# A change to a kernel

A Trainium2 kernel in raw Bass. Each change is traced through the code before it is run; then its result is given, and at the end why.

## The inputs

From the reference program:

~~~python
D_MODEL = 2048
BATCH = 1
SEQ = 256
DEPTH = 1
DEC_BATCH = 8
DEC_SEQ = 4
PAST_LEN = 2048
PAGE_SIZE = 128
N_MEM = 256
D_MIX = D_MODEL
D_A = D_MIX // 4
D_B = D_MIX // 4
D_C = D_MIX // 2
CONV_A_WIDTH = 31
S5_GROUP = 16
S5_GROUPS = D_B // S5_GROUP
S5_STATE = 64
SSD_HEAD_DIM = 64
SSD_HEADS = D_C // SSD_HEAD_DIM
SSD_GROUPS = 2
SSD_HPG = SSD_HEADS // SSD_GROUPS
SSD_STATE = 128
SSD_CONV_WIDTH = 4
SSD_CHUNK = 128
D_XBC = D_C + 2 * SSD_GROUPS * SSD_STATE
D_IN = 2 * D_A + D_B + D_C + D_XBC + SSD_HEADS
IN_SPLITS = (D_A, 2 * D_A, 2 * D_A + D_B, 2 * D_A + D_B + D_C, 2 * D_A + D_B + D_C + D_XBC)
XA_HEADS = 4
XA_HEAD_DIM = D_MODEL // XA_HEADS
D_FF = 5504
FFN_CONV_WIDTH = 3
EPS = 1e-6
kernel_name = "hymba_style_conv_s5_ssd_hybrid_step"
~~~

The reference program's inputs, by name, type and shape:

~~~text
x_prompt: float32 [1, 256, 2048]
x_sample: float32 [8, 4, 2048]
mem_prompt: float32 [1, 256, 2048]
cache_mem_k: float32 [1, 8, 256, 4, 512]
cache_mem_v: float32 [1, 8, 256, 4, 512]
state_conv_a: float32 [1, 8, 30, 512]
state_s5_re: float32 [1, 8, 32, 64]
state_s5_im: float32 [1, 8, 32, 64]
state_conv_c: float32 [1, 8, 3, 1536]
state_ssd: float32 [1, 8, 16, 64, 128]
state_ffn_conv: float32 [1, 8, 2, 5504]
norm_mix_w: float32 [1, 2048]
w_in: float32 [1, 2048, 4112]
conv_a_w: float32 [1, 31, 512]
conv_a_b: float32 [1, 512]
ln_a_w: float32 [1, 512]
ln_a_b: float32 [1, 512]
s5_lam_re: float32 [1, 32, 64]
s5_lam_im: float32 [1, 32, 64]
s5_log_dt: float32 [1, 32]
s5_b_re: float32 [1, 32, 64, 16]
s5_b_im: float32 [1, 32, 64, 16]
s5_c_re: float32 [1, 32, 16, 64]
s5_c_im: float32 [1, 32, 16, 64]
s5_d: float32 [1, 512]
s5_glu_w: float32 [1, 512, 512]
s5_glu_b: float32 [1, 512]
conv_c_w: float32 [1, 4, 1536]
conv_c_b: float32 [1, 1536]
ssd_dt_bias: float32 [1, 16]
ssd_a_log: float32 [1, 16]
ssd_d: float32 [1, 16]
ssd_norm_w: float32 [1, 1024]
w_out: float32 [1, 2048, 2048]
norm_xa_w: float32 [1, 2048]
norm_mem_w: float32 [1, 2048]
xa_wq: float32 [1, 2048, 2048]
xa_wk: float32 [1, 2048, 2048]
xa_wv: float32 [1, 2048, 2048]
xa_wo: float32 [1, 2048, 2048]
norm_ffn_w: float32 [1, 2048]
ffn_w_gate: float32 [1, 2048, 5504]
ffn_w_up: float32 [1, 2048, 5504]
ffn_conv_w: float32 [1, 3, 5504]
ffn_conv_b: float32 [1, 5504]
ffn_w_down: float32 [1, 5504, 2048]
final_norm_w: float32 [2048]
~~~

## The kernel

This version passes the check below. Parts that the changes do not touch are left out, as marked.

~~~python
import math
from contextlib import ExitStack
import concourse.bass as bass
from concourse import mybir
F32 = mybir.dt.float32
F32R = mybir.dt.float32r
ALU = mybir.AluOpType
ACT = mybir.ActivationFunctionType
AX = mybir.AxisListType
P = 128
D = 2048
KT = D // P
NP, NB, NL = 256, 8, 4
NS = NB * NL
T = NP + NS
GW = 512
GM = GW // P
# ... lines 18 to 23 left out
WC, HC = 4, 3
# ... lines 25 to 30 left out
XH, XD = 4, 512
NM = 256
MT = NM // P
FF = 5504
FT = FF // P
EPS = 1e-6
# ... lines 37 to 43 left out
SERIES = {
# ... lines 45 to 49 left out
    "act_sample": (("kc_hi", 64), ("v_hi", 32)),
    "dve_sample": (("kc_lo", 64), ("v_lo", 32)),
    "dve_setup": (("s5_arg", 2), ("theta", 1), ("bc_padded", 4), ("dt_read", 1), ("dt_dve", 3),
                  ("dt_rows", 1), ("u_done", 8), ("conv_a", 4), ("conv_c_taps", 12)),
# ... lines 54 to 60 stand in the diff
PLACE = {}
for series, kinds in SERIES.items():
    before = 0
# ... lines 64 to 74 left out
    def link(self, ins):
        self.step(ins)
        self.sync()
def hymba_step(nc, I, O):
    ctx = ExitStack()
    sems = {}
    def S(name):
        name = PLACE.get(name, (name, 0))[0]
        if name not in sems:
            sems[name] = ctx.enter_context(nc.semaphore(name))
        return sems[name]
    def at(name, count):
        return S(name), count + PLACE.get(name, (name, 0))[1]
    def alloc(stack, name, shape, dt=F32):
        return stack.enter_context(nc.sbuf_tensor(name, shape, dt))
    with ctx:
        def sb(name, shape, dt=F32):
            return alloc(ctx, name, shape, dt)
        ident = sb("ident", [P, P])
        ones = sb("ones", [P, P])
# ... lines 95 to 102 left out
        xT = sb("xT", [P, KT, T])
        ssq = sb("ssq", [P, T])
        sqt = sb("sqt", [P, T])
        rstd = sb("rstd", [P, T])
        hbuf = sb("hbuf", [P, 2, T])
        raw = sb("raw", [P, 4, 1024])
        msum = sb("msum", [P, 6])
        xsum = sb("xsum", [P, 2, 3])
        pairs = sb("pairs", [P, 2])
        gcol_b = sb("gcol_b", [P, 4])
        def col(base):
            return prm[:, base:base + 1]
        C_MIX, C_XA, C_MEM, C_FFN, C_FIN, C_CAB, C_LNW, C_LNB, C_S5D, C_GLB, C_SNW, C_CCB = \
# ... lines 116 to 214 left out
        whi = sb("whi", [P, 2, 1024], F32R)
        wlo = sb("wlo", [P, 2, 1024], F32R)
        lev = ExitStack()
        qT = alloc(lev, "qT", [P, KT, T])
        kv = alloc(lev, "kv", [P, 2, MT, D])
        kc_hi = alloc(lev, "kc_hi", [P, 2, 4, NM], F32R)
        kc_lo = alloc(lev, "kc_lo", [P, 2, 4, NM], F32R)
# ... lines 222 to 244 left out
        lev.close()
        lev = ExitStack()
# ... lines 247 to 252 stand in the diff
        def vsplit(ap, n):
            return ap.rearrange("p (a b) -> p a b", a=n)
        def up_sample(t):
            return v3(up[:, t, UP:UP + NB * US], US)
# ... lines 257 to 260 left out
        NA = 8 * 8
        NKV = 8 * 8
        NS_B = NA + NKV
        G_OUT, G_Q, G_O, G_FF = 0, 4, 8, 12
        FPAIRS = FF // GW
        FTAIL = (FF - FPAIRS * GW) // P
# ... lines 267 to 273 stand in the diff
        def ssd_at(y, first):
            j, r = divmod(y - first, SSD_STEP)
            return j if r == 0 and 0 <= j < YT else None
        w_in = I["w_in"][0]
# ... lines 278 to 283 left out
        def wait_raw(eng, fill, slot):
            eng.wait_ge(*at(f"raw_loaded{slot}", 16 * (fill + 1)))
# ... lines 286 to 294 left out
        def wait_used_B(eng, g, r):
            if r < 0:
                g, r = g - 1, r + 8
            if isinstance(g, int) and g < 0:
                return
            if r < 7:
                eng.wait_ge(*at("b_slab", 7 * g + (r + 1)))
            elif isinstance(g, int) and g >= NG_B - 2:
                eng.wait_ge(*at("b_acc", 4 * (NG_B - 2) + FTAIL * (g - NG_B + 3)))
            else:
                eng.wait_ge(*at("b_acc", 4 * g + 4))
# ... lines 306 to 313 left out
        def _(sp):
# ... lines 315 to 335 left out
            for g, cg_ in enumerate(GORDER):
                for s in range(8):
                    sl = 8 * g + s
                    wait_used_A(sp, sl - 4)
# ... lines 340 to 343 left out
                if g == 4:
                    sp.wait_ge(*at("s5_prod", 2 * SJ))
# ... lines 346 to 350 left out
            for g in range(8):
                w = I["xa_wk"][0] if g < 4 else I["xa_wv"][0]
                for s in range(8):
                    sl = NA + 8 * g + s
# ... lines 355 to 362 stand in the diff
                        sp.wait_ge(*at("w_lo", 8 * g + (s - 3)))
                    sp.dma_start(slab_dst(s % 4, width), slab_src(w, s, c0, width))\
                      .then_inc(S(f"raw_loaded{s % 4}"), 16)
            def four_groups(w, g0):
                loop(sp, 4, lambda i: split_group(w, g0 + i, i * GW))
# ... lines 368 to 388 stand in the diff
                split_group(I["ffn_w_up"][0], G_FF + 1 + 2 * i, i * GW)
            loop(sp, FPAIRS, gate_up)
            split_group(I["ffn_w_gate"][0], G_FF + 2 * FPAIRS, FPAIRS * GW, FTAIL * P)
            split_group(I["ffn_w_up"][0], G_FF + 1 + 2 * FPAIRS, FPAIRS * GW, FTAIL * P)
            wd = I["ffn_w_down"][0].rearrange("(f p) n -> f p n", p=P)
            for half in range(2):
                c0 = half * DG * P
                def down(f, j):
                    sp.wait_ge(*at("w_lo", NB_DOWN + half * FT + f - 3))
                    slot = (NB_DOWN + half * FT + j) % 4
                    src = wd[f, :, c0:c0 + DG * P] if isinstance(f, int) \
                        else wd[bass.ds(f, 1), :, c0:c0 + DG * P].rearrange("a p n -> p (a n)")
                    sp.dma_start(raw[:, slot, :], src).then_inc(S(f"raw_loaded{slot}"), 16)
                def four(i):
                    for j in range(4):
                        down(4 * i + j, j)
# ... lines 405 to 410 stand in the diff
        def _(pool):
            me = Own(pool, S("pool_step"))
            me.step(pool.memset(ident[:, :], 0.0))
            me.step(pool.memset(ones[:, :], 1.0))
# ... lines 415 to 420 left out
            me.step(pool.affine_select(out=ident[:, :], in_=ident[:, :], compare_op=ALU.not_equal, fill=1.0,
                                       base=0, pattern=[[-1, P]], channel_multiplier=1))
            me.step(pool.affine_select(out=negmask[:, :], in_=negmask[:, :], compare_op=ALU.is_ge, fill=-1e30,
                                       base=0, pattern=[[1, P]], channel_multiplier=-1))
            vneg = v3(negs[:, :], NL)
            me.step(pool.affine_select(out=vneg, in_=vneg, compare_op=ALU.is_ge, fill=-1e30,
                                       base=0, pattern=[[NL, NB], [1, NL]], channel_multiplier=-1))
            me.step(pool.affine_select(out=g4[:, :], in_=g4[:, :], compare_op=ALU.is_ge, fill=0.0,
                                       base=0, pattern=[[-32, 4]], channel_multiplier=1))
# ... lines 430 to 433 left out
            me.step(pool.affine_select(out=vneg, in_=vneg, compare_op=ALU.is_ge, fill=-1e30,
                                       base=0, pattern=[[-NL, NB], [0, NL]], channel_multiplier=1))
            me.step(pool.affine_select(out=g4[:, :], in_=g4[:, :], compare_op=ALU.is_ge, fill=0.0,
                                       base=15, pattern=[[32, 4]], channel_multiplier=-1))
            pool.memset(bpad[:, :, :, :], 0.0).then_inc(S("consts"), 1)
# ... lines 439 to 450 stand in the diff
            for h in range(XH):
                rows_h = bmask[NS * h:NS * (h + 1), :]
                me.link(pool.affine_select(out=rows_h, in_=rows_h, compare_op=ALU.is_ge, fill=0.0,
                                           base=0, pattern=[[-NL, NB]], channel_multiplier=1))
                me.link(pool.affine_select(out=rows_h, in_=rows_h, compare_op=ALU.is_ge, fill=0.0,
                                           base=NL - 1, pattern=[[NL, NB]], channel_multiplier=-1))
# ... lines 457 to 485 left out
            for j in range(YT):
                pool.wait_ge(*at("gated", j + 1))
                dst = ssq if j < 4 else sqt
                me.link(pool.tensor_tensor(hbuf[:, 1, :], zs[:, j, :], zs[:, j, :], ALU.mult))
                q = pool.tensor_tensor(dst[:, :], dst[:, :], hbuf[:, 1, :], ALU.add)
                if j % 4 == 3:
                    q.then_inc(S("gate_sq"), 1)
# ... lines 493 to 499 stand in the diff
                    pool.wait_ge(*at("sum_mm", n + 1))
                me.link(pool.memset(ssq[:, :], 0.0))
                if n == 2:
                    def pair(i, mt=GM):
                        for m in range(mt):
                            pool.wait_ge(*at("silu", 4 * i + m + 1))
                            pool.tensor_tensor(cg[:, m, :], cg[:, m, :], rstd[:, :], ALU.mult)\
# ... lines 507 to 513 stand in the diff
                        pool.memset(pad[:, :, :, :].bitcast(F32), 0.0).then_inc(S("pads"), 1)
                    pool.wait_ge(*at("pv", 8))
# ... lines 516 to 521 stand in the diff
                return pe.matmul(out, lhsT=l, rhs=r, start=start, stop=stop)
            pe.wait_ge(*at("consts", 1))
            pe.wait_ge(*at("x_loaded", 48))
            for k in range(KT):
# ... lines 526 to 530 left out
                pe.transpose(bk[:, NP:T], xtok[0:NS, 2, k * P:(k + 1) * P], ident[0:NS, 0:NS]).then_inc(S("s0_t"), 1)
# ... lines 532 to 535 left out
            pe.transpose(B[0][:, 224:348], rows[0:124, 2, :], ident[0:124, 0:124]).then_inc(S("s0_t"), 1)
            pe.wait_ge(*at("norm_r", 2))
# ... lines 538 to 540 left out
            q.then_inc(S("sum_mm"), 1)
# ... lines 542 to 595 left out
            def export(r):
# ... lines 597 to 607 left out
                else:
# ... lines 609 to 614 left out
                    for t in range(4):
# ... lines 616 to 618 left out
                        else:
                            c0 = (4 * (r - 1) + t) * NB * HC
# ... lines 621 to 634 left out
            def hook_in(x):
# ... lines 636 to 667 left out
                if x == 10:
                    pe.wait_ge(*at("s0_turned", 25))
                    pe.wait_ge(*at("in_read", 4))
                    for r in range(4):
                        for i in range(2):
                            for jt in range(4):
                                l, row = s5_lhs(i, 4 * jt + r)
                                c0 = (4 * i + jt) * NS
# ... lines 676 to 780 left out
            def k_turn(g):
                for i in range(2):
# ... lines 783 to 785 left out
                    for d in range(2):
                        for t in range(MT):
                            c0 = g * GW + (2 * i + d) * P
# ... lines 789 to 877 left out
            def split_group(g, bank0, bank_free, ready, width=GW, between=None):
                for s in range(8):
                    pe.wait_ge(*at("w_lo", 8 * g + (s + 1)))
                    for m in range(width // P):
                        if s == 0:
                            bank_free(m)
                        for kk in range(2):
                            if m == 0:
                                ready(2 * s + kk)
                            k = 2 * s + kk
                            q = split_mm(B[bank0 + m][:, 0:T], s % 2, kk * width + m * P, hhi[:, k, :], hlo[:, k, :],
                                         s == 0 and kk == 0, s == 7 and kk == 1)
                        if s == 7:
                            q.then_inc(S("b_acc"), 1)
                    if s < 7:
                        q.then_inc(S("b_slab"), 1)
                    if between:
                        between(s)
            def never(_):
                pass
            def four_groups(g0, before, read, ready, between=None):
                split_group(g0, 0, before, ready, between=between)
                with pe.Fori(1, 3) as i:
                    split_group(g0 + i, 0, lambda m: pe.wait_ge(*at(read, 4 * i + (m - 3))), never)
                split_group(g0 + 3, 4, never, never)
# ... lines 903 to 914 left out
            four_groups(G_OUT, before_out, "x_out", ready_cat)
            four_groups(G_Q, lambda m: pe.wait_ge(*at("x_out", 9 + m)), "q_read",
                        lambda k: pe.wait_ge(*at("hxa", k + 1)), mean_square(1))
# ... lines 918 to 926 left out
            def p_turn(n):
                pe.wait_ge(*at("p_norm", n + 1))
                if n >= 2:
                    pe.wait_ge(*at("pT", n - 1))
                for t in range(MT):
                    q = pe.transpose(B[2 + n % 2][:, t * P:(t + 1) * P], pr[:, n % 2, t * P:(t + 1) * P], ident[:, :])
                q.then_inc(S("p_t"), 1)
            def p_values(n):
                h, l = divmod(n, 2)
                pe.wait_ge(*at("pT", n + 1))
                if n >= 2:
                    pe.wait_ge(*at("o_lo", n - 1))
                for d in range(4):
                    for t in range(MT):
                        c0 = (4 * h + d) * P
                        q = mm(B[4 + n % 2][:, d * P:(d + 1) * P], vtok[:, t, c0:c0 + P], pT[:, n % 2, t, :],
                               t == 0, t == MT - 1)
                q.then_inc(S("pv"), 1)
# ... lines 945 to 951 stand in the diff
                    for d in range(2):
                        for t in range(MT):
                            c0 = (4 * h + 2 * i + d) * P
                            q = pe.transpose(B[4 + 2 * (u % 2) + i][:, d * NM + t * P:d * NM + (t + 1) * P],
                                             kv[:, b % 2, t, c0:c0 + P], ident[:, :])
                    q.then_inc(S("kc_t"), 1)
            def sample_scores(u):
                b, h = divmod(u, XH)
                pe.wait_ge(*at("kc_lo", 2 * u + 2))
                if h == 0 and b >= 2:
                    pe.wait_ge(*at("s_kept", b - 1))
                for d in range(4):
                    k = 4 * h + d
                    q = padded_mm(B[b % 2][:, 0:NM], (qs_hi[:, k, :, :], qs_lo[:, k, :, :]),
                                  (kc_hi[:, u % 2, d, :], kc_lo[:, u % 2, d, :]), k == 0, k == KT - 1)
                q.then_inc(S("s_scores"), 1)
            def padded_mm(out, left, right, first, last):
                left = [x.rearrange("p h t -> p (h t)") for x in left]
                pe.matmul(out, lhsT=left[0], rhs=right[0], start=first, stop=False)
# ... lines 971 to 981 stand in the diff
            for u in range(NB * XH + 1):
                if u < NB * XH:
# ... lines 984 to 992 left out
            for b in range(NB):
                for h in range(XH):
                    n = XH * b + h
                    pe.wait_ge(*at("v_lo", n + 1))
# ... lines 997 to 1005 stand in the diff
            for d in range(4):
                q = pe.transpose(B[4][:, d * P:(d + 1) * P], osum[:, d * P:(d + 1) * P], ident[:, :])
# ... lines 1008 to 1010 left out
            def ff_columns(s):
# ... lines 1012 to 1017 left out
                for r in range(2):
                    lo, hi_ = (0, 32) if r == 0 else (32, FT)
# ... lines 1020 to 1023 left out
            four_groups(G_O, never, "x_o", lambda k: ready_o(k) if k == 0 else None, ff_columns)
            def before_up(m):
                pe.wait_ge(*at("ff_cols", 3))
                pe.wait_ge(*at("norm_v", 3))
            split_group(G_FF, 0, lambda m: pe.wait_ge(*at("x_o", 9 + m)), lambda k: pe.wait_ge(*at("hffn", k + 1)),
                        between=mean_square(2))
# ... lines 1030 to 1034 left out
            split_group(G_FF + 1 + 2 * FPAIRS, 4, lambda m: pe.wait_ge(*at("act", 4 * FPAIRS + m - 3)), never, FTAIL * P)
            pe.wait_ge(*at("act", FT))
# ... lines 1037 to 1043 left out
            for half in range(2):
                base = half * FT
                def down(f, j, first, last):
                    pe.wait_ge(*at("w_lo", NB_DOWN + base + f + 1))
                    pe.wait_ge(*at("a_lo", base + f + 1))
                    slot = (NB_DOWN + base + j) % 2
                    for m in range(DG):
                        if first and half == 1:
                            pe.wait_ge(*at("x_down", m + 1))
# ... lines 1053 to 1056 left out
                with pe.Fori(1, FT // 4) as i:
                    for j in range(4):
                        down(4 * i + j, j, False, False)
                for j in range(FT % 4):
# ... lines 1061 to 1080 stand in the diff
            me = Own(sc_, S("act_step"))
            def row_load(dst, src):
                sc_.dma_start(dst, src).then_inc(S("rows_loaded"), 16)
            def tiles(ap):
# ... lines 1085 to 1098 left out
            sc_.dma_start(hcol[:, 0:1], I["ssd_a_log"][0].unsqueeze(1)).then_inc(S("hcol_loaded"), 16)
            sc_.dma_start(hcol[:, 1:2], I["ssd_dt_bias"][0].unsqueeze(1)).then_inc(S("hcol_loaded"), 16)
            sc_.wait_ge(*at("x_loaded", 48))
            for t in range(3):
                w = P if t < 2 else NS
                a(hT[:, :, :].rearrange("p a b -> p (a b)")[0:w, 0:D], xtok[0:w, t, :], ACT.Square,
                  accum_out=xsum[0:w, 0, t:t + 1]).then_inc(S("x_sq"), 1)
# ... lines 1106 to 1224 left out
            for t in range(4):
                sc_.wait_ge(*at("centred", t + 1))
                a(th[:, t, :], va[:, t, :], ACT.Square).then_inc(S("conf_sq"), 1)
            in_evac(7)
            for k in range(KT):
                sc_.wait_ge(*at("mem_t", k // 2 + 1))
                a(memT[:, k, :], B[(6, 7, 2, 3)[(k // 2) % 4]][:, (k % 2) * NM:(k % 2 + 1) * NM], ACT.Copy,
                  scale=col(C_MEM + k)).then_inc(S("memT"), 1)
            sc_.wait_ge(*at("conf_read", 1))
            a(rstd[:, :], rstd[:, :], ACT.Sqrt).then_inc(S("conf_s"), 1)
            for t in range(4):
                sc_.wait_ge(*at("conf_scaled", t + 1))
                a(va[:, t, :], va[:, t, :], ACT.Silu, bias=col(C_LNB + t)).then_inc(S("conf_silu"), 1)
            for t in range(4):
                sc_.wait_ge(*at("conf_silu", t + 1))
                a(hhi[:, t, :], va[:, t, :], ACT.Copy).then_inc(S("cat_a_hi"), 1)
# ... lines 1241 to 1247 left out
            sc_.wait_ge(*at("st_s5", 64))
            sc_.wait_ge(*at("st_conv_a", 32))
# ... lines 1250 to 1255 stand in the diff
                if g >= 4:
                    sc_.wait_ge(*at("k_t", 2 * (g - 4) + 2))
                for t in range(MT):
                    sc_.wait_ge(*at("kv_acc", 2 * g + t + 1))
                    a(vtok[:, t, (g % 4) * GW:(g % 4 + 1) * GW], B[t][:, :], ACT.Copy).then_inc(S("kv_read"), 1)
                for t in range(MT):
                    sc_.wait_ge(*at("kv_read", 2 * g + t + 1))
                    sc_.dma_start((O["p_mem_k"] if g < 4 else O["p_mem_v"])[0, 0][t * P:(t + 1) * P, g % 4, :],
                                  vtok[:, t, (g % 4) * GW:(g % 4 + 1) * GW]).then_inc(S("st_kv"), 16)
# ... lines 1265 to 1269 left out
            def ssd_a(j):
                if 0 < j < YT - 1:
                    sc_.wait_ge(*at(f"st_ssd{(j - 1) % 2}", 16 * ((j - 1) // 2 + 1)))
# ... lines 1273 to 1285 left out
                for i in range(2):
# ... lines 1287 to 1289 left out
                    a(s0T[:, 4 * i:4 * i + 4, :], v3(B[6 + i][:, :], P), ACT.Copy).then_inc(S("s0_T"), 1)
            def ssd_b(j):
                sc_.wait_ge(*at("upd_read", 2 * j + 2))
                sc_.dma_start(s0_dst[j], s0[:, j % 2, :, :]).then_inc(S(f"st_ssd{j % 2}"), 16)
            for y in range(NKV):
# ... lines 1295 to 1308 left out
                if y == GATE_AT:
                    for g in range(2):
# ... lines 1311 to 1327 stand in the diff
            def groups_1_to_3(g0, after_slab):
                with sc_.Fori(1, 3) as i:
                    for s in range(8):
                        split(g0 + i, s)
# ... lines 1332 to 1334 left out
            def h_hi(w_col, x_name, k):
                sc_.wait_ge(*at(x_name, k + 1))
                a(hhi[:, k, :], xT[:, k, :], ACT.Copy, scale=col(w_col + k)).then_inc(S("h_hi"), 1)
# ... lines 1338 to 1343 left out
            def first_group_after_norm(n, g, w_col, x_name):
                split(g, 0)
                split(g, 1)
                for k in range(12, KT):
                    h_hi(w_col, x_name, k)
# ... lines 1349 to 1355 stand in the diff
            groups_1_to_3(G_Q, lambda s: None)
            SCALE = 1.0 / math.sqrt(XD)
            for n in range(8 + 1):
# ... lines 1359 to 1364 left out
                if n >= 1:
# ... lines 1366 to 1370 left out
                    a(pT[:, o % 2, :, :], v3(B[2 + o % 2][:, 0:NM], P), ACT.Copy).then_inc(S("pT"), 1)
# ... lines 1372 to 1375 left out
            for h in range(XH):
                a(qs_hi[:, 4 * h:4 * h + 4, h, :], qT[:, 4 * h:4 * h + 4, NP:T], ACT.Copy).then_inc(S("qs_hi"), 1)
            for u in range(NB * XH):
                for i in range(2):
# ... lines 1380 to 1382 left out
                    a(kc_hi[:, u % 2, 2 * i:2 * i + 2, :], v3(B[4 + 2 * (u % 2) + i][:, :], NM), ACT.Copy)\
                        .then_inc(S("kc_hi"), 1)
# ... lines 1385 to 1388 left out
            sc_.wait_ge(*at("pads", 4))
            for h in range(XH):
# ... lines 1391 to 1402 stand in the diff
            sc_.wait_ge(*at("os_t", 1))
            a(hhi[:, :, NP:T].rearrange("p (h d) t -> p h d t", d=4),
              B[4][:, :].rearrange("p (d h t) -> p h d t", d=4, h=XH), ACT.Copy).then_inc(S("os_hi"), 1)
# ... lines 1406 to 1408 left out
            sc_.dma_start(frow[0:3 * FT - 86, 1, :], cw[86:3 * FT, :]).then_inc(S("ff_rows"), 16)
            sc_.dma_start(frow[3 * FT - 86:86, 1, :], tiles(I["ffn_conv_b"][0])).then_inc(S("ff_rows"), 16)
# ... lines 1411 to 1419 left out
            def affine(i, m):
# ... lines 1421 to 1424 left out
                a(cg[:, m, :], gs[:, m, :], ACT.Identity, scale=pcol(2, f), bias=pcol(3, f)).then_inc(S("aff"), 1)
                a(spad[:, m, :, 2:2 + NL], vsplit(gs[:, m, NP:T], NB), ACT.Copy).then_inc(S("aff"), 1)
# ... lines 1427 to 1451 left out
            for r in range(11):
                w = P * (min(4 * r + 4, FT) - 4 * r)
                sc_.wait_ge(*at("fx_t", r + 1))
                a(fx(r)[:, 0:w], B[r % 8][0:18, 0:w], ACT.Copy).then_inc(S("fx_read"), 1)
            sc_.wait_ge(*at("fx_read", 11))
            for room, f0, nf in ((kT, 0, 4096), (vtok, 4096, FF - 4096)):
                rows_ = room[:, :, :].rearrange("p a b -> p (a b)")
                sc_.dma_start(O["p_ffn_conv"][0, 0][:, f0:f0 + nf], rows_[0:2, 0:nf]).then_inc(S("st_ffn"), 16)
                sc_.dma_start(O["s_ffn_conv"][0].rearrange("b r n -> (b r) n")[:, f0:f0 + nf],
                              rows_[2:18, 0:nf]).then_inc(S("st_ffn"), 16)
            for half in range(2):
                base = half * FT
                def down(f, j, turn):
                    n = NB_DOWN + base + j
                    slot = n % 2
                    wait_raw(sc_, (NS_B + n) // 4 + turn, n % 4)
                    if half == 0 and isinstance(f, int) and f < 2:
                        wait_used_B(sc_, NG_B - 1, 6 + f)
                    else:
                        sc_.wait_ge(*at("d_slab", base + f - 1))
                    a(whi[:, slot, :], raw[:, n % 4, :], ACT.Copy).then_inc(S("w_hi"), 1)
                    a(ahi[:, slot, :], one(act, f), ACT.Copy).then_inc(S("a_hi"), 1)
                for j in range(4):
                    down(j, j, 0)
                with sc_.Fori(1, FT // 4) as i:
                    for j in range(4):
# ... lines 1478 to 1499 stand in the diff
            def turned(n, *copies):
                v.wait_ge(*at("s0_t", n + 1))
                for i, (dst, src) in enumerate(copies):
                    q = v.tensor_copy(dst, src)
                q.then_inc(S("s0_turned"), 1)
            for k in range(KT):
                turned(k, (xT[:, k, :], B[4 + k % 3][:, 0:T]))
                if k == 11:
                    v.wait_ge(*at("x_sq", 3))
                    v.tensor_scalar(xsum[:, 0, 0:2], xsum[:, 0, 0:2], 1.0 / D, EPS, ALU.mult, ALU.add)
                    v.tensor_scalar(xsum[0:NS, 0, 2:3], xsum[0:NS, 0, 2:3], 1.0 / D, EPS, ALU.mult, ALU.add)\
                        .then_inc(S("norm_v"), 1)
                if k == 14:
                    v.wait_ge(*at("norm_s", 1))
                    v.reciprocal(xsum[:, 1, 0:2], xsum[:, 0, 0:2]).then_inc(S("norm_r"), 1)
                    v.reciprocal(xsum[0:NS, 1, 2:3], xsum[0:NS, 0, 2:3]).then_inc(S("norm_r"), 1)
# ... lines 1516 to 1521 left out
            v.wait_ge(*at("sum_mm", 1))
            me.link(v.tensor_copy(rstd[:, :], B[7][:, 0:T]))
# ... lines 1524 to 1544 stand in the diff
            v.wait_ge(*at("s5_exp", 1))
            tt(c(1), lr, c(0), ALU.mult).then_inc(S("s5_arg"), 1)
            me.link(tt(c(2), li, c(0), ALU.mult))
            me.link(ts(c(3), c(2), 1.0 / TWO_PI, MAGIC, ALU.mult, ALU.add))
# ... lines 1549 to 1553 left out
            ts(c(5), c(5), -0.5, math.pi / 2, ALU.mult, ALU.add).then_inc(S("s5_arg"), 1)
# ... lines 1555 to 1836 left out
            dst = tokT[:, :, :].rearrange("p (q c) h -> p q c h", q=3)
# ... lines 1838 to 1901 left out
            def split(g, s, width=GW):
                v.wait_ge(*at("w_hi", 8 * g + (s + 1)))
                wsl = slice(0, 2 * width)
                tt(wlo[:, s % 2, wsl], raw[:, s % 4, wsl], whi[:, s % 2, wsl].bitcast(F32), ALU.subtract)\
                    .then_inc(S("w_lo"), 1)
# ... lines 1907 to 1917 left out
            def h_lo(n, w_col, name, k):
                v.wait_ge(*at("h_hi", KT * (n - 1) + k + 1))
# ... lines 1920 to 1934 left out
            def h_lo_early(n, w_col, name):
                def after_slab(s):
                    if s >= 2:
                        for k in (2 * s - 4, 2 * s - 3):
                            h_lo(n, w_col, name, k)
                return after_slab
            def first_group_after_norm(n, g, w_col, name, evac, meanwhile=None):
                split(g, 0)
# ... lines 1943 to 1948 stand in the diff
                v.wait_ge(*at("sum_mm", n + 1))
                v.tensor_scalar(rstd[:, :], B[4][:, 0:T], 1.0 / D, EPS, ALU.mult, ALU.add)\
                    .then_inc(S("norm_v"), 1)
                split(g, 7)
                v.wait_ge(*at("norm_s", n + 1))
# ... lines 1954 to 1960 left out
            for g in range(2):
                v.wait_ge(*at("gate_s", g + 1))
                buf = rstd[:, :] if g == 0 else hbuf[:, 0, :]
                me.link(v.reciprocal(buf, buf))
# ... lines 1965 to 1976 stand in the diff
            first_group_after_norm(1, G_Q, C_XA, "hxa", add_out)
            groups_1_to_3(G_Q, q_scale, lambda s: None)
            for m in range(GM):
                q_scale(3, m)
            SCALE = 1.0 / math.sqrt(XD)
            def row_max(src, n, name):
                me.link(v.reduce_max(sm[:, n, 0:1], src, axis=AX.X))
                ts(sm[:, n, 1:2], sm[:, n, 0:1], -SCALE, None, ALU.mult).then_inc(S(name), 1)
            def normalise(buf, n, name):
                me.link(v.reciprocal(sm[:, n, 3:4], sm[:, n, 2:3]))
                ts(buf, buf, sm[:, n, 3:4], None, ALU.mult).then_inc(S(name), 1)
            for n in range(8 + 1):
# ... lines 1989 to 1993 left out
                if n >= 1:
# ... lines 1995 to 1997 left out
                    tt(hlo[:, 4 * h:4 * h + 4, l * P:(l + 1) * P], v3(B[4 + o % 2][:, :], P),
                       hhi[:, 4 * h:4 * h + 4, l * P:(l + 1) * P].bitcast(F32), ALU.subtract).then_inc(S("o_lo"), 1)
# ... lines 2000 to 2013 left out
            def keep_values(b):
                v.wait_ge(*at("pv_sample", XH * (b + 1)))
                keep(b, "o_kept", osum[:, :], B[2 + b % 2], XD)
            for u in range(NB * XH):
                for i in range(2):
                    v.wait_ge(*at("kc_hi", 2 * u + i + 1))
                    half = slice(2 * i, 2 * i + 2)
                    tt(kc_lo[:, u % 2, half, :], v3(B[4 + 2 * (u % 2) + i][:, :], NM),
                       kc_hi[:, u % 2, half, :].bitcast(F32), ALU.subtract).then_inc(S("kc_lo"), 1)
# ... lines 2023 to 2029 left out
            for h in range(XH):
                v.wait_ge(*at("pTs_hi", 4))
                tt(pTs_lo[:, :, h, h, :], v3(B[4][:, 0:NM], P)[:, :, NS * h:NS * (h + 1)],
                   pTs_hi[:, :, h, h, :].bitcast(F32), ALU.subtract).then_inc(S("pTs_lo"), 1)
# ... lines 2034 to 2042 stand in the diff
            v.wait_ge(*at("os_hi", 1))
            tt(hlo[:, :, NP:T].rearrange("p (h d) t -> p h d t", d=4),
               B[4][:, :].rearrange("p (d h t) -> p h d t", d=4, h=XH),
               hhi[:, :, NP:T].bitcast(F32).rearrange("p (h d) t -> p h d t", d=4), ALU.subtract)\
# ... lines 2047 to 2049 left out
            def ffn_columns():
                v.wait_ge(*at("ff_t", 1))
                v.tensor_copy(fprm[:, :, :], v3(B[5][:, 0:4 * FT], FT)).then_inc(S("ff_cols"), 1)
# ... lines 2053 to 2063 left out
            def gate_scale(i, m):
                f = 4 * i + m
                v.wait_ge(*at("b_acc", 4 * G_FF + 8 * i + m + 1))
                tt(gs[:, m, :], B[m][:, 0:T], rstd[:, :], ALU.mult).then_inc(S("g_read"), 1)
# ... lines 2068 to 2119 left out
            def add_half(hf):
                v.wait_ge(*at("d_slab", (hf + 1) * FT))
                for m in range(DG):
                    x_ = xT[:, DG * hf + m, :]
                    tt(x_, B[m][:, 0:T], x_, ALU.add).then_inc(S("x_down"), 1)
            for half in range(2):
                base = half * FT
                def down(f, j):
                    slot = (NB_DOWN + base + j) % 2
                    v.wait_ge(*at("w_hi", NB_DOWN + base + f + 1))
                    tt(wlo[:, slot, :], raw[:, (NB_DOWN + base + j) % 4, :], whi[:, slot, :].bitcast(F32),
                       ALU.subtract).then_inc(S("w_lo"), 1)
                    v.wait_ge(*at("a_hi", base + f + 1))
# ... lines 2133 to 2139 left out
                with v.Fori(1, FT // 4) as i:
                    for j in range(4):
                        down(4 * i + j, j)
# ... lines 2143 to 2149 stand in the diff
    ("p_conv_c", (1, 1, HC, 1536)), ("p_ssd", (1, 1, NH, HP, NST)), ("p_ffn_conv", (1, 1, 2, FF)),
    ("p_mem_k", (1, 1, NM, XH, XD)), ("p_mem_v", (1, 1, NM, XH, XD)),
    ("s_conv_a", (1, NB, HA, 512)), ("s_s5_re", (1, NB, SG, SP_)), ("s_s5_im", (1, NB, SG, SP_)),
# ... lines 2153 to 2170 left out
~~~

## The check

Each version is built for the chip and then run in the instruction-level simulator with its race detector on. The run must end, and the outputs must be finite and agree with the reference within bounds. A version can fail by a data race, a semaphore race, a deadlock, NaN or inf, wrong values, a read of memory that it has not written, or a refusal by the build. The simulator fills memory that was never written with NaN and refuses most reads of bytes that still belong to an earlier tile.

## Change 1, to the kernel above

~~~diff
--- before.py
+++ after.py
@@ -54,7 +54,7 @@
     "dve_mixers": (("centred", 4), ("conf_read", 1), ("conf_scaled", 4), ("cat_a", 4), ("tok_read", 3),
                    ("gate_read", 2), ("gate_scaled", 8), ("cat_c", 8), ("qs_lo", 4), ("s_kept", 8), ("ps_max", 1),
                    ("ps_norm", 1), ("pTs_lo", 4), ("o_kept", 8), ("os_lo", 1)),
-    "dve_norms": (("hmix", 16), ("hxa", 16), ("hffn", 16), ("hfin", 16)),
+    "dve_norms": (("hmix", 16), ("hxa", 16), ("hffn", 16), ("hfin", 8)),
     "pe_mixers": (("glu_mm", 4), ("ex_mm", 5), ("conf_mm", 2), ("mem_t", 8), ("tok_mm", 1), ("ps_t", 1),
                   ("os_t", 1)),
 }
@@ -247,6 +247,10 @@
         fT = alloc(lev, "fT", [P, KT, T])
         yst = alloc(lev, "yst", [P, 6, 512])
         lev.close()
+        def v_slot(n):
+            if n % 4 < 2:
+                return [x[:, n % 4, :].rearrange("p (t d) -> p t d", t=MT) for x in (whi, wlo)]
+            return [x[:, n % 4 - 2, :, :].rearrange("p (t a) m -> p t (a m)", t=MT) for x in (kc_hi, kc_lo)]
         B = [ctx.enter_context(nc.psum_tensor(f"bank{i}", [P, 512], F32)) for i in range(8)]
         def v3(ap, n):
             return ap.rearrange("p (a b) -> p a b", b=n)
@@ -267,7 +271,8 @@
         NG_B = G_FF + 2 * FPAIRS + 2
         NB_DOWN = NG_B * 8
         DG = 8
-        S5_AT = 13
+        SQ_AT = FT - DG
+        S5_AT = 15
         GLU_AT, EXPORT_AT, CONF_AT = 50, 56, 61
         TOKENS_AT, STATES_AT, CB_AT, SSD_AT, SSD_HALF, SSD_STEP, GATE_AT = 1, 6, 9, 12, 3, 6, 60
         K_TURN_AT = (10, 17, 29, 35)
@@ -355,8 +360,10 @@
                     wait_used_A(sp, sl - 4)
                     sp.dma_start(slab_dst(sl % 4, GW), slab_src(w, s, (g % 4) * GW, GW))\
                       .then_inc(S(f"raw_loaded{sl % 4}"), 16)
-            def split_group(w, g, c0, width=GW):
+            def split_group(w, g, c0, width=GW, between=None):
                 for s in range(8):
+                    if between:
+                        between(s)
                     if isinstance(g, int) and g == 0 and s < 4:
                         wait_used_A(sp, NS_B + s - 4)
                     else:
@@ -368,21 +375,29 @@
             k_rows = I["cache_mem_k"][0].rearrange("b (t p) h d -> b p t (h d)", p=P)
             v_rows = I["cache_mem_v"][0].rearrange("b (t p) h d -> b p t (h d)", p=P)
             four_groups(I["w_out"][0], G_OUT)
-            sp.wait_ge(*at("cat_c", 8))
-            for i in range(2):
-                sp.wait_ge(*at(f"st_ssd{i}", 16 * 4))
-            for b in range(2):
-                sp.dma_start(kv[:, b % 2, :, :], k_rows[b]).then_inc(S(f"kv_loaded{b % 2}"), 16)
-            four_groups(I["xa_wq"][0], G_Q)
+            def load_cache(rows_, b, t):
+                sp.dma_start(kv[:, b % 2, t, :], rows_[b][:, t, :]).then_inc(S(f"kv_loaded{b % 2}"), 16)
+            def early_cache(s):
+                if s == 0:
+                    sp.wait_ge(*at("cat_c", 8))
+                    for i in range(2):
+                        sp.wait_ge(*at(f"st_ssd{i}", 16 * 4))
+                if s % 2:
+                    load_cache(k_rows, s // 4, (s // 2) % 2)
+            split_group(I["xa_wq"][0], G_Q, 0, between=early_cache)
+            with sp.Fori(1, 4) as i:
+                split_group(I["xa_wq"][0], G_Q + i, i * GW)
             for b in range(2, NB):
                 sp.wait_ge(*at("kc_t", 8 * (b - 1)))
-                sp.dma_start(kv[:, b % 2, :, :], k_rows[b]).then_inc(S(f"kv_loaded{b % 2}"), 16)
+                for t in range(MT):
+                    load_cache(k_rows, b, t)
             for b in range(NB):
                 if b < 2:
                     sp.wait_ge(*at("kc_t", 8 * (NB - 1 + b)))
                 else:
                     sp.wait_ge(*at("v_lo", XH * (b - 1)))
-                sp.dma_start(kv[:, b % 2, :, :], v_rows[b]).then_inc(S(f"kv_loaded{b % 2}"), 16)
+                for t in range(MT):
+                    load_cache(v_rows, b, t)
             four_groups(I["xa_wo"][0], G_O)
             def gate_up(i):
                 split_group(I["ffn_w_gate"][0], G_FF + 2 * i, i * GW)
@@ -405,6 +420,16 @@
                 loop(sp, FT // 4, four)
                 for j in range(FT % 4):
                     down(FT - FT % 4 + j, j)
+            for n in range(4):
+                for t in range(3):
+                    w = P if t < 2 else NS
+                    if t == 1:
+                        sp.wait_ge(*at("y_read_d", n + 1))
+                    else:
+                        sp.wait_ge(*at("y_read_a", 2 * n + 1 + t // 2))
+                    dst = O["y_prompt"][0, t * P:(t + 1) * P, n * 512:(n + 1) * 512] if t < 2 \
+                        else O["y_sample"].rearrange("b l d -> (b l) d")[:, n * 512:(n + 1) * 512]
+                    sp.dma_start(dst, yst[0:w, 3 * (n % 2) + t, :]).then_inc(S(f"st_y{n % 2}"), 16)
             for name, n in STORES.items():
                 sp.wait_ge(*at(name, 16 * n))
         @block.gpsimd
@@ -439,12 +464,12 @@
             pool.memset(ssq[:, :], 0.0).then_inc(S("consts"), 1)
             me.sync()
             pool.wait_ge(*at("consts", 2))
-            def squares(n, ready, base):
-                for k in range(KT):
-                    pool.wait_ge(*at(ready, base + k + 1))
+            def squares(ready, tiles=KT):
+                for k in range(tiles):
+                    pool.wait_ge(*at(ready, k + 1))
                     me.link(pool.tensor_tensor(sqt[:, :], xT[:, k, :], xT[:, k, :], ALU.mult))
                     q = pool.tensor_tensor(ssq[:, :], ssq[:, :], sqt[:, :], ALU.add)
-                    if k == KT - 1:
+                    if k == tiles - 1:
                         q.then_inc(S("ssq_done"), 1)
                     else:
                         me.link(q)
@@ -493,7 +518,7 @@
                     pool.wait_ge(*at("gate_sq", j // 4 + 1))
                 else:
                     me.link(q)
-            for n, (ready, base, summed) in enumerate((("x_out", 0, 1), ("x_o", 0, 2), ("x_down", 0, 3))):
+            for n, ready in enumerate(("x_out", "x_o", "x_down")):
                 if n == 0:
                     pool.wait_ge(*at("gate_mm", 2))
                 else:
@@ -507,7 +532,7 @@
                                 .then_inc(S("gate_n"), 1)
                     loop(pool, FPAIRS, pair)
                     pair(FPAIRS, FTAIL)
-                squares(n + 1, ready, base)
+                squares(ready, KT if n < 2 else DG)
                 if n == 0:
                     pool.wait_ge(*at("scores", 8))
                     for pad in (qs_hi, qs_lo):
@@ -516,6 +541,9 @@
                     pool.wait_ge(*at("st_kv", 16 * STORES["st_kv"]))
                     for pad in (pTs_hi, pTs_lo):
                         pool.memset(pad[:, :, :, :, :].bitcast(F32), 0.0).then_inc(S("pads"), 1)
+            pool.wait_ge(*at("ssq_done", 3))
+            for k in range(DG):
+                pool.tensor_scalar(xT[:, k, :], xT[:, k, :], col(C_FIN + k), None, ALU.mult).then_inc(S("xw"), 1)
         @block.tensor
         def _(pe):
             def mm(out, l, r, start=True, stop=True):
@@ -945,7 +973,7 @@
             def turn_k(u):
                 b, h = divmod(u, XH)
                 if h == 0:
-                    pe.wait_ge(*at(f"kv_loaded{b % 2}", 16 * (b // 2 + 1)))
+                    pe.wait_ge(*at(f"kv_loaded{b % 2}", 32 * (b // 2 + 1)))
                 if u >= 2:
                     pe.wait_ge(*at("kc_lo", 2 * (u - 1)))
                 for i in range(2):
@@ -971,11 +999,13 @@
                 pe.matmul(out, lhsT=left[0], rhs=right[1], start=False, stop=False)
                 return pe.matmul(out, lhsT=left[1], rhs=right[0], start=False, stop=last)
             scores(0)
-            for n in range(8):
+            for n in range(8 + 1):
                 if n < 7:
                     scores(n + 1)
-                p_turn(n)
-                p_values(n)
+                if n < 8:
+                    p_turn(n)
+                if n >= 1:
+                    p_values(n - 1)
             pe.wait_ge(*at("p_exp", 8))
             pe.wait_ge(*at("o_lo", 8))
             pe.wait_ge(*at("qs_lo", 4))
@@ -997,9 +1027,8 @@
                     if h == 0 and b >= 2:
                         pe.wait_ge(*at("o_kept", b - 1))
                     for t in range(MT):
-                        c0 = t * XD
                         q = padded_mm(B[2 + b % 2][:, 0:XD], (pTs_hi[:, t, h, :, :], pTs_lo[:, t, h, :, :]),
-                                      (whi[:, n % 2, c0:c0 + XD], wlo[:, n % 2, c0:c0 + XD]),
+                                      [x[:, t, :] for x in v_slot(n)],
                                       h == 0 and t == 0, h == XH - 1 and t == MT - 1)
                     q.then_inc(S("pv_sample"), 1)
             pe.wait_ge(*at("o_kept", NB))
@@ -1061,20 +1090,34 @@
                     f = FT - FT % 4 + j
                     down(f, j, False, f == FT - 1)
             pe.wait_ge(*at("ssq_done", 3))
-            mm(B[0][:, 0:T], ones[:, :], ssq[:, :]).then_inc(S("sum_mm"), 1)
-            pe.wait_ge(*at("x_down", 16))
-            pe.wait_ge(*at("norm_v", 4))
+            pe.wait_ge(*at("x_down", DG + 1))
+            mm(B[0][:, 0:T], ones[:, :], ssq[:, :], True, False)
+            for k in range(DG, KT):
+                pe.wait_ge(*at("fin_sq", k - DG + 1))
+                q = mm(B[0][:, 0:T], ones[:, :], act[:, SQ_AT + k - DG, :], False, k == KT - 1)
+            q.then_inc(S("sum_mm"), 1)
+            pe.wait_ge(*at("x_down", KT))
             for k in range(KT):
-                pe.wait_ge(*at("hfin", k + 1))
+                if k < DG:
+                    pe.wait_ge(*at("xw", k + 1))
+                else:
+                    pe.wait_ge(*at("hfin", k - DG + 1))
                 set_ = (k // 4) % 2
                 if k % 4 == 0 and k >= 8:
-                    pe.wait_ge(*at("y_read", 3 * (k // 4 - 1)))
+                    pe.wait_ge(*at("y_read_a", 2 * (k // 4 - 1)))
+                    pe.wait_ge(*at("y_read_d", k // 4 - 1))
                 for t in range(3):
                     w = P if t < 2 else NS
                     q = pe.transpose(B[1 + 3 * set_ + t][0:w, (k % 4) * P:(k % 4 + 1) * P],
-                                     fT[:, k, t * P:t * P + w], ident[:, :])
+                                     (xT if k < DG else fT)[:, k, t * P:t * P + w], ident[:, :])
                     if k % 4 == 3 and t == 2:
                         q.then_inc(S("y_t"), 1)
+                if k == 3:
+                    pe.wait_ge(*at("norm_v", 4))
+                    for t in range(3):
+                        w = P if t < 2 else NS
+                        q = mm(B[7][0:w, t:t + 1], rstd[:, t * P:t * P + w], ident[:, 0:1])
+                    q.then_inc(S("col_t"), 1)
         @block.scalar
         def _(sc_):
             a = sc_.activation
@@ -1250,6 +1293,11 @@
             sc_.wait_ge(*at("st_conv_c", 96))
             for j in range(2):
                 sc_.dma_start(s0[:, j, :, :], s0_src[j]).then_inc(S(f"s0_loaded{j}"), 16)
+            def split(g, s, width=GW):
+                slot = s % 2
+                wait_raw(sc_, NS_B // 4 + 2 * g + s // 4, s % 4)
+                wait_used_B(sc_, g, s - 2)
+                a(whi[:, slot, 0:2 * width], raw[:, s % 4, 0:2 * width], ACT.Copy).then_inc(S("w_hi"), 1)
             def kv_out(g):
                 if g == 4:
                     sc_.wait_ge(*at("st_kv", 16 * 8))
@@ -1311,17 +1359,15 @@
                         sc_.wait_ge(*at("gate_read", g + 1))
                         buf = rstd[:, :] if g == 0 else hbuf[:, 0, :]
                         a(buf, buf, ACT.Sqrt).then_inc(S("gate_s"), 1)
-                if y == GATE_AT + 2:
+                if y == NKV - 1:
+                    split(G_OUT, 0)
+                    split(G_OUT, 1)
+                if y == NKV - 1:
                     for j in range(YT):
                         sc_.wait_ge(*at("gate_scaled", j + 1))
                         a(hhi[:, 8 + j, :], zs[:, j, :], ACT.Copy).then_inc(S("cat_c_hi"), 1)
                     for i in range(2):
                         sc_.wait_ge(*at(f"st_ssd{i}", 16 * 4))
-            def split(g, s, width=GW):
-                slot = s % 2
-                wait_raw(sc_, NS_B // 4 + 2 * g + s // 4, s % 4)
-                wait_used_B(sc_, g, s - 2)
-                a(whi[:, slot, 0:2 * width], raw[:, s % 4, 0:2 * width], ACT.Copy).then_inc(S("w_hi"), 1)
             def root(n):
                 sc_.wait_ge(*at("norm_v", n + 1))
                 a(rstd[:, :], rstd[:, :], ACT.Sqrt).then_inc(S("norm_s"), 1)
@@ -1349,7 +1395,7 @@
                 for s in range(2, 8):
                     split(g, s)
                 root(n)
-            for s in range(8):
+            for s in range(2, 8):
                 split(G_OUT, s)
             groups_1_to_3(G_OUT, h_hi_early(C_XA, "x_out"))
             first_group_after_norm(1, G_Q, C_XA, "x_out")
@@ -1391,12 +1437,12 @@
                 a(pTs_hi[:, :, h, h, :], v3(B[4][:, 0:NM], P)[:, :, NS * h:NS * (h + 1)], ACT.Copy)\
                     .then_inc(S("pTs_hi"), 1)
             for b in range(NB):
-                sc_.wait_ge(*at(f"kv_loaded{b % 2}", 16 * ((NB + b) // 2 + 1)))
+                sc_.wait_ge(*at(f"kv_loaded{b % 2}", 32 * ((NB + b) // 2 + 1)))
                 for h in range(XH):
                     n = XH * b + h
-                    if n >= 2:
-                        sc_.wait_ge(*at("pv_sample", n - 1))
-                    a(v3(whi[:, n % 2, :], XD), kv[:, b % 2, :, h * XD:(h + 1) * XD], ACT.Copy)\
+                    if n >= 4:
+                        sc_.wait_ge(*at("pv_sample", n - 3))
+                    a(v_slot(n)[0], kv[:, b % 2, :, h * XD:(h + 1) * XD], ACT.Copy)\
                         .then_inc(S("v_hi"), 1)
             sc_.wait_ge(*at("pv_sample", NB * XH))
             split(G_O, 0)
@@ -1478,22 +1524,22 @@
                         down(4 * i + j, j, i)
                 for j in range(FT % 4):
                     down(FT - FT % 4 + j, j, FT // 4)
-            root(3)
+            for k in range(DG, KT):
+                sc_.wait_ge(*at("x_down", k + 1))
+                a(act[:, SQ_AT + k - DG, :], xT[:, k, :], ACT.Square).then_inc(S("fin_sq"), 1)
+            sc_.wait_ge(*at("col_t", 1))
+            a(xsum[:, 0, 0:2], B[7][:, 0:2], ACT.Sqrt)
+            a(xsum[0:NS, 0, 2:3], B[7][0:NS, 2:3], ACT.Sqrt).then_inc(S("norm_s"), 1)
+            sc_.wait_ge(*at("norm_r", 4))
             for n in range(4):
-                for t in range(3):
+                sc_.wait_ge(*at("y_t", n + 1))
+                if n >= 2:
+                    sc_.wait_ge(*at(f"st_y{n % 2}", 16 * 3))
+                for t in (0, 2):
                     w = P if t < 2 else NS
                     slot = 3 * (n % 2) + t
-                    sc_.wait_ge(*at("y_t", n + 1))
-                    if n >= 2:
-                        sc_.wait_ge(*at(f"st_y{n % 2}", 16 * 3))
-                    a(yst[0:w, slot, :], B[1 + slot][0:w, :], ACT.Copy).then_inc(S("y_read"), 1)
-                for t in range(3):
-                    w = P if t < 2 else NS
-                    slot = 3 * (n % 2) + t
-                    sc_.wait_ge(*at("y_read", 3 * n + t + 1))
-                    dst = O["y_prompt"][0, t * P:(t + 1) * P, n * 512:(n + 1) * 512] if t < 2 \
-                        else O["y_sample"].rearrange("b l d -> (b l) d")[:, n * 512:(n + 1) * 512]
-                    sc_.dma_start(dst, yst[0:w, slot, :]).then_inc(S(f"st_y{n % 2}"), 16)
+                    a(yst[0:w, slot, :], B[1 + slot][0:w, :], ACT.Copy, scale=xsum[0:w, 1, t:t + 1])\
+                        .then_inc(S("y_read_a"), 1)
         @block.vector
         def _(v):
             me = Own(v, S("dve_step"))
@@ -1524,21 +1570,6 @@
             for k in range(KT):
                 v.scalar_tensor_tensor(out=hT[:, k, :], in0=xT[:, k, :], scalar=col(C_MIX + k), in1=rstd[:, :],
                                        op0=ALU.mult, op1=ALU.mult).then_inc(S("hmix"), 1)
-            def norm(n, bank, w_col, out, name, lo):
-                v.wait_ge(*at("sum_mm", n + 1))
-                v.tensor_scalar(rstd[:, :], B[bank][:, 0:T], 1.0 / D, EPS, ALU.mult, ALU.add)\
-                    .then_inc(S("norm_v"), 1)
-                v.wait_ge(*at("norm_s", n + 1))
-                me.link(v.reciprocal(rstd[:, :], rstd[:, :]))
-                for k in range(KT):
-                    if lo and k >= 2:
-                        v.wait_ge(*at(name, k - 1))
-                    v.scalar_tensor_tensor(out=out(k), in0=xT[:, k, :], scalar=col(w_col + k), in1=rstd[:, :],
-                                           op0=ALU.mult, op1=ALU.mult).then_inc(S("h32" if lo else name), 1)
-                    if lo and k >= 1:
-                        lo(k - 1)
-                if lo:
-                    lo(KT - 1)
             lr, li = prm[:, C_LR:C_LR + SJ], prm[:, C_LI:C_LI + SJ]
             c = lambda i: sc[:, i, :]
             tt, ts, stt = v.tensor_tensor, v.tensor_scalar, v.scalar_tensor_tensor
@@ -1943,6 +1974,7 @@
                 split(g, 1)
                 for m in range(GM):
                     evac(3, m)
+                for m in range(GM):
                     h_lo(n, w_col, name, 12 + m)
                 for s in range(2, 7):
                     split(g, s)
@@ -1965,12 +1997,14 @@
             for j in range(YT):
                 stt(zs[:, j, :], zs[:, j, :], col(C_SNW + j), rstd[:, :] if j < 4 else hbuf[:, 0, :],
                     ALU.mult, ALU.mult).then_inc(S("gate_scaled"), 1)
+            split(G_OUT, 0)
+            split(G_OUT, 1)
             for j in range(YT):
                 v.wait_ge(*at("cat_c_hi", j + 1))
                 q = tt(hlo[:, 8 + j, :], zs[:, j, :], hhi[:, 8 + j, :].bitcast(F32), ALU.subtract)
                 q.then_inc(S("cat_c"), 1)
             v.wait_ge(*at("cat_c", 8))
-            for s in range(8):
+            for s in range(2, 8):
                 split(G_OUT, s)
             add_out = lambda i, m: x_add(G_OUT, "x_out", i, m)
             groups_1_to_3(G_OUT, add_out, h_lo_early(1, C_XA, "hxa"))
@@ -2034,9 +2068,9 @@
             for n in range(NB * XH):
                 b, h = divmod(n, XH)
                 v.wait_ge(*at("v_hi", n + 1))
-                tt(v3(wlo[:, n % 2, :], XD), kv[:, b % 2, :, h * XD:(h + 1) * XD],
-                   v3(whi[:, n % 2, :], XD).bitcast(F32), ALU.subtract).then_inc(S("v_lo"), 1)
-                if h == 1 and b > 0:
+                v_hi, v_lo = v_slot(n)
+                tt(v_lo, kv[:, b % 2, :, h * XD:(h + 1) * XD], v_hi.bitcast(F32), ALU.subtract).then_inc(S("v_lo"), 1)
+                if h == 3 and b > 0:
                     keep_values(b - 1)
             keep_values(NB - 1)
             split(G_O, 0)
@@ -2143,7 +2177,22 @@
                 for j in range(FT % 4):
                     down(FT - FT % 4 + j, j)
             add_half(1)
-            norm(3, 0, C_FIN, lambda k: fT[:, k, :], "hfin", None)
+            v.wait_ge(*at("x_down", KT))
+            for k in range(DG, KT):
+                ts(fT[:, k, :], xT[:, k, :], col(C_FIN + k), None, ALU.mult).then_inc(S("hfin"), 1)
+                if k == DG + 3:
+                    v.wait_ge(*at("sum_mm", 4))
+                    ts(rstd[:, :], B[0][:, 0:T], 1.0 / D, EPS, ALU.mult, ALU.add).then_inc(S("norm_v"), 1)
+            v.wait_ge(*at("norm_s", 4))
+            v.reciprocal(xsum[:, 1, 0:2], xsum[:, 0, 0:2]).then_inc(S("norm_r"), 1)
+            v.reciprocal(xsum[0:NS, 1, 2:3], xsum[0:NS, 0, 2:3]).then_inc(S("norm_r"), 1)
+            v.wait_ge(*at("norm_r", 4))
+            for n in range(4):
+                slot = 3 * (n % 2) + 1
+                v.wait_ge(*at("y_t", n + 1))
+                if n >= 2:
+                    v.wait_ge(*at(f"st_y{n % 2}", 16 * 3))
+                ts(yst[:, slot, :], B[1 + slot][:, :], xsum[:, 1, 1:2], None, ALU.mult).then_inc(S("y_read_d"), 1)
 OUTPUTS = [
     ("y_prompt", (1, NP, D)), ("y_sample", (NB, NL, D)),
     ("p_conv_a", (1, 1, HA, 512)), ("p_s5_re", (1, 1, SG, SP_)), ("p_s5_im", (1, 1, SG, SP_)),
~~~

### Trace

1. Hunks in order.
- `SERIES`: `hfin` 16 to 8, last of `dve_norms`.
- `v_slot`: four sample-value slots over `whi/wlo` and `kc_hi/kc_lo`.
- `SQ_AT = 35`; `S5_AT` 13 to 15.
- SP: `between` hook, `early_cache`, per-`t` cache loads (two increments of 16 on `kv_loaded`), y stores moved from ACT.
- Pool: `squares(ready, tiles)`, 8 tiles for `x_down`; `xw` scales `xT[0..7]`.
- PE: `32*` waits, `p_values` one trip later, `v_slot` operands, the final sum in `B[0]`, `col_t` in `B[7]`, transposes from `xT` or `fT`.
- ACT: `split` defined earlier; slabs 0 and 1 of `G_OUT` at `y == NKV - 1`; value slots; `fin_sq`, root of `B[7]`, `y_read_a`.
- DVE: `norm` removed, evacuations grouped, early `split(G_OUT, 0/1)`, value slots, new tail with `y_read_d`.

2. `hfin` is incremented for k = 8..15, 8 times. PE waits `k - DG + 1`, 1..8. It is last in its series, so no later offset moves. Count agrees.

3. `v_slot` shapes: `whi[:, n % 4, :]`, 1024 wide, becomes [P,2,512]. `kc_hi[:, i, :, :]` is [P,4,256], and "(t a) m" with t=2 gives [P,2,512]. Both are F32R, as before; each matmul operand `x[:, t, :]` is [P,512], one bank of output.

4. Could n=2 write `kc_hi` slot 0 while sample scores still read it? ACT's value loop follows `pTs_hi`, made from `B[4]`, the transposed probabilities. Those come from scores kept over all eight b, after PE's last score matmul. The exact wait line before `pTs_hi` is left out, but the data itself passes through every score. For n=4, ACT waits `pv_sample` 1, which is n=0 done; for n=31, `pv_sample` 28, which is n=27 done, the same slot 3. DVE's `v_lo` follows `v_hi`, so the low slot is covered by the same count.

5. Does `keep_values` at h == 3 deadlock? At b=1, DVE does v_lo for n=7 first, needing `v_hi` 8, hence `pv_sample` 4: n=0..3, which wait for no `o_kept`. Then `keep_values(0)` gives `o_kept` 1. PE's b=2, h=0 waits `o_kept` 1. At b=7, n=31 needs `pv_sample` 28, batch 6, whose gate `o_kept` 5 came at n=23. No circle.

6. Cache loads. `early_cache`: s=1 (b0,t0), s=3 (b0,t1), s=5 (b1,t0), s=7 (b1,t1). The `cat_c` and `st_ssd` waits stand at s=0. PE waits 32, 32, 64, ... per parity. ACT for value b=0 waits 32*5 = 160: four key batches give 128, the value pair 160. The Trainium skill warns that DMAs in flight sharing a semaphore can fill each other's partial counts. Here the wait is for the full total, and the next pair on that semaphore is issued only after `kc_t` or `v_lo`, which follow the wait.

7. `sp.Fori(1, 4)` gives i=1..3 after the static group; the exclusive bound agrees with `Fori(1, FT // 4)` followed by the remainder 40..42.

8. PE's shifted `p_values`. Trip n: scores(n+1), p_turn(n), p_values(n-1). Trip 0 has no values; trip 8 has only p_values(7). p_turn(2) waits `pT` 1; p_values(2), in trip 3, waits `pT` 3 and `o_lo` 1. ACT and DVE also loop `range(8 + 1)` with `o` delayed by one: `pT` of o needs p_turn(o) from PE's trip o, one earlier. `o_lo` for n-1 comes in DVE's trip n, and PE's p_turn(n) precedes p_values(n-1). Parts of both loops are left out; the printed pieces form no circle.

9. `first_group_after_norm`: evacuations 0..3 come before the four `h_lo`. ACT's `h_hi` for 12..15 needs only `x_out`/`x_o`, so the grouping releases them sooner.

10. Early `split(G_OUT, 0/1)`. ACT waits for raw fill 32 in slot 0; SP's load needs slab 124 consumed. `wait_used_B(0, -2)` returns at g < 0. DVE issues `gate_scaled` before waiting `w_hi` 1, so ACT's later `gate_scaled` waits are met: no deadlock. Slabs 2..7 follow, each count once.

11. Does anything earlier still own the bytes of `whi` and `wlo`? ACT's write now precedes its wait on `st_ssd`, and DVE's precedes `cat_c`. The lines before `whi = sb(...)` are left out, so an alias with a mixer buffer cannot be shown or excluded. It stays open without a printed conflict.

12. `S5_AT` = 15: its hook lines and companions on the other engines are left out. SP's `s5_prod` wait stands after slab 39's load. Nothing printed shows a hook past it.

13. Final sum. PE waits `x_down` 9, so DVE has read `B[0]` of half 1, then starts the accumulation with `ones`×`ssq`. Eight more matmuls use `act[:, 35..42, :]`, start False, the last with stop at k=15. No other group opens in `B[0]`. `ssq` holds tiles 0..7, so all sixteen squares are counted.

14. May ACT overwrite `act[35..42]`? It waits `x_down` 9 or more, which follows `d_slab` 86, which follows every `a_lo`; the reads of `act` are finished. Might `fT`/`yst` overlay `act`? If `act` starts that region, tail 35*1152 = 40320 lies past fT+yst = 18432+12288 = 30720. The base is not printed; the chosen tail is consistent with disjointness.

15. Pool's `xw` writes `xT[0..7]` in place after `ssq_done` 3, its own last read. ACT squares only k ≥ 8, DVE scales only k ≥ 8, and PE waits `xw` k+1. SBUF operands with a [P,1] scalar, so no PSUM access by Pool.

16. Is there a circle in the tail? DVE gives `hfin` 1..4, waits `sum_mm` 4 (needs `fin_sq` 8 and `ssq_done`), gives `norm_v` 4. PE at k == 3 waits `norm_v` 4 after `xw` 4. It then gives `col_t`; ACT roots; DVE, after `hfin` 8, takes `norm_s` 4 and brings `norm_r` from 2 to 4. PE's k=8 waits `y_read_a` 2 and `y_read_d` 1, both reachable after `norm_r` 4. Closed without a cycle.

17. Columns. All rows of `rstd` are equal after the ones matmul, so `rstd` block times `ident[:, 0:1]` picks row 0: [w,1] at column t. `B[7]` was released at `x_down` 16. ACT's roots read only written cells, 0:NS for t=2. One `norm_s` increment on the second root covers the first, since ScalarE's queue is strict FIFO by the Trainium skill and both are that engine's own operations.

18. Output banks: ACT reads 1, 3 or 4, 6; DVE 2 or 5; PE writes the other set. No bank is shared between the two readers. For n=2 both wait `st_y0` 48, the three stores of n=0; further increments need `y_read_a` 5, itself after that 48. SP's waits are 2n+1, n+1, 2n+2, and each parity gets 6 stores, the same total as before.

19. Weighing: printed counts, slots and banks close. The riskiest new access is the early write of `whi` ahead of `st_ssd` (step 11), undecided by printed lines; among those that can be decided, the four-slot reuse is closed by `pv_sample` at `n - 3`. The forecast is a pass, with moderate doubt left by hidden aliases and `S5_AT`.

Verdict before the run: it passes the check (chance of passing: 69 in 100).

### Result

The version passed the check.

## Why change 1 passed

A near version failed with a data race:

~~~text
RaceCondition: Single-core race (core 0)
READ(xT) without proper synchronization with prior op WRITE(xT) which is DVE instruction #2013, but this READ is only synchronized with DVE instructions through #2012.
Prior Instruction I-13484 : DVE TensorTensor wait:S[d_slab]>=86 out=[dt.float32@xT_set+2304:[[4608, 128], [1, 288]]] in=[dt.float32@bank0_set:[[512, 128], [1, 288]], dt.float32@xT_set+2304:[[4608, 128], [1, 288]]] op=AluOpType.add  update:S[x_down]++1
[cut]
~~~

From that version to this one:

~~~diff
--- before.py
+++ after.py
@@ -2178,4 +2178,5 @@
                     down(FT - FT % 4 + j, j)
             add_half(1)
+            v.wait_ge(*at("x_down", KT))
             for k in range(DG, KT):
                 ts(fT[:, k, :], xT[:, k, :], col(C_FIN + k), None, ALU.mult).then_inc(S("hfin"), 1)
~~~

The riskiest place is the start of the new DVE tail. `add_half(1)` writes `xT[8..15]`, and the `hfin` loop on the same engine then reads those tiles.

The line that holds it is `v.wait_ge(*at("x_down", KT))`. Each add increments `x_down` once, so 16 means all eight adds of half 1 are complete.

The near version lacks only that line. Its message names the add at `xT_set+2304`: 2304 / 288 = 8, so tile 8, the first add of half 1, DVE #2013. The reader is cut from the message; likely it is the `ts` at k = 8, since ACT's square of tile 8 waits `x_down` 9.

The rule is the message's: the checker does not take DVE program order as ordering a write before a read. The Trainium skill's VectorE page agrees that the DRAIN does not make a same-engine read-after-write safe.

The old `norm` needed no such line. It first waited `sum_mm`, which followed `ssq_done`, and Pool's `squares` had then waited `x_down` 16. Now the `sum_mm` wait comes only after k = 11, so without the new line tiles 8 to 11 are read with no wait.

On the chip (not run), seven adds lie between that write and the read of tile 8; the page measured that one intervening DVE op removed the stale read.

The trace in hindsight. The forecast was right. But the real cause was not reached: step 1 leaves the added `x_down` wait out of its DVE line, and step 16 takes the tail as "DVE gives `hfin` 1..4", testing it for a circle and not for the read after DVE's own adds. Step 19 names another access as the riskiest.

Step 17 rests completion of the first root on "strict FIFO"; the page gives queue order there, not completion order.

Steps 4, 8, 11, 12 and 14 leaned on left-out lines. For the checker, the pass settles the early `whi` write, `S5_AT` = 15 and the reuse of `act`; it settles nothing about the chip.

To carry over. When a rewritten tail moves or drops a wait that came through other engines, check whether the next instructions read what the same VectorE queue has just written, and look for a wait on the writer's own semaphore.
